# A change to a kernel

A Trainium2 kernel in Tile. Each change is traced through the code before it is run; then its result is given, and at the end why.

## The inputs

From the reference program:

~~~python
D_MODEL = 1024
BATCH = 1
SEQ = 1024
DEPTH = 1
HEAD_DIM = 64
W_FOX = (D_MODEL * 3 // 8) // HEAD_DIM * HEAD_DIM
N_HEADS_FOX = W_FOX // HEAD_DIM
CONV_CH = D_MODEL // 4
W_DIL = D_MODEL - W_FOX - CONV_CH
N_HEADS_DIL = W_DIL // HEAD_DIM
DILATION_PAIRS = ((128, 1), (512, 4), (2048, 16))
CONV_K = 31
FFN_CONV_K = 3
D_FF = ((8 * D_MODEL // 3 + 127) // 128) * 128
Q_BLOCK = 128
EPS = 1e-6
OFF_QA = 0
OFF_KA = OFF_QA + W_FOX
OFF_VA = OFF_KA + W_FOX
OFF_FA = OFF_VA + W_FOX
OFF_QB = OFF_FA + N_HEADS_FOX
OFF_KB = OFF_QB + W_DIL
OFF_VB = OFF_KB + W_DIL
OFF_GV = OFF_VB + W_DIL
OFF_GG = OFF_GV + CONV_CH
N_IN = OFF_GG + CONV_CH
kernel_name = 'hybrid_fox_dilated_conformer_convffn'
_first_inputs = setup_inputs
_narrow_inputs = setup_inputs
~~~

The reference program's inputs, by name, type and shape:

~~~text
x: float32 [1, 1024, 1024]
ln1_g: float32 [1, 1024]
w_in: float32 [1, 1024, 2822]
b_forget: float32 [1, 6]
g_out_fox: float32 [1, 384]
g_out_dil: float32 [1, 384]
conv_w: float32 [1, 31, 256]
conv_b: float32 [1, 256]
cnorm_g: float32 [1, 256]
cnorm_b: float32 [1, 256]
w_o: float32 [1, 1024, 1024]
ln2_g: float32 [1, 1024]
w_up: float32 [1, 1024, 5632]
ffn_conv_w: float32 [1, 3, 5632]
ffn_conv_b: float32 [1, 5632]
w_down: float32 [1, 2816, 1024]
g_final: float32 [1024]
~~~

## The kernel

This version passes the check below.

~~~python
from contextlib import ExitStack, nullcontext
import concourse.bass as bass
import concourse.tile as tile
from concourse import mybir
from concourse._compat import with_exitstack
F32 = mybir.dt.float32
F32R = mybir.dt.float32r
BF16 = mybir.dt.bfloat16
AF = mybir.ActivationFunctionType
ALU = mybir.AluOpType
PSUM = bass.MemoryType.PSUM
P = 128
S = 1024
D = 1024
DT = D // P
NT = S // P
HALF = 512
NFOX = 6
NPAIR = 3
DFF = 2816
NFF = DFF // P
EPS = 1e-6
W0, W1, W2, W3 = 1.0, 0.4, 1.4, 2.0
BIG = 1e30
NOUT1 = 8
N2 = 0
FE = (0, 6, 5, 4)
ORD = (1, 6, 7, 5, 4, 2, 3)
PARTS = ((0, 1, 2), (3, 4, 5), (6, 7, 8))
NPR = 9
SPOS, TPOS = 3, 1
LAST = 2 * NPR
NL = NFF - LAST
C_LN1, C_LN2, C_GF, C_GFOX, C_GDIL = 0, 8, 16, 24, 27
C_CB, C_CNG, C_CNB, C_CW = 30, 32, 34, 36
C_FW = C_CW + 62
C_FB = C_FW + 3 * 44
C_BF = C_FB + 44
N_PAR = C_BF + NFOX
@with_exitstack
def hybrid_trunk(ctx: ExitStack, tc: tile.TileContext, xT, par, win, wvf, wo, wup, wdn,
                 tri, ident, dtab, outT):
    nc = tc.nc
    V, A, G, T = nc.vector, nc.scalar, nc.gpsimd, nc.tensor
    cp = ctx.enter_context(tc.tile_pool(name="cp", bufs=1))
    wp = ctx.enter_context(tc.tile_pool(name="wp", bufs=4))
    ap_ = ctx.enter_context(tc.tile_pool(name="ap", bufs=16))
    dram = ctx.enter_context(tc.tile_pool(name="dram", bufs=1, space=bass.MemoryType.DRAM))
    A.preload_act_table_set("natural_log_exp_and_others")
    prm = cp.tile([P, N_PAR], F32, name="prm")
    onf = cp.tile([P, P], F32, name="onf")
    V.memset(onf, 1.0)
    epst = cp.tile([P, 1], F32, name="epst")
    V.memset(epst, EPS)
    def ln_exp_set():
        tc.keep_in_program_order(A.preload_act_table_set("natural_log_exp_and_others"))
    def col(c):
        return prm[:, c:c + 1]
    def act_tile(name, dt=F32R):
        return ap_.tile([P, S], dt, tag="act", name=name, bufs=16)
    def pair_tile(name, shape=None, dt=F32R):
        return ap_.tile(shape or [P, S], dt, tag="pair", name=name, bufs=8)
    def load_w(src, kt, name, hi_eng=None, lo_eng=None):
        with tc.high_priority():
            raw = wp.tile([P, 4, P], F32, tag="raw", name=f"raw_{name}", bufs=2)
            nc.sync.dma_start(raw[:, 0:kt, :], src)
            hi = wp.tile([P, 4, P], F32R, tag="wh", name=f"wh_{name}", bufs=3)
            lo = wp.tile([P, 4, P], F32R, tag="wl", name=f"wl_{name}", bufs=3)
            if hi_eng is G:
                G.tensor_scalar(hi[:, 0:kt], raw[:, 0:kt], 1.0, 0.0, op0=ALU.mult, op1=ALU.add)
            elif hi_eng is V:
                V.tensor_copy(hi[:, 0:kt], raw[:, 0:kt])
            else:
                A.copy(hi[:, 0:kt], raw[:, 0:kt])
            (lo_eng or G).tensor_sub(lo[:, 0:kt], raw[:, 0:kt], hi[:, 0:kt].bitcast(F32))
        return [(hi[:, j, :], lo[:, j, :]) for j in range(kt)]
    def load_chunk(src, kt, name, **kw):
        w = []
        for k0 in range(0, kt, 4):
            n = min(4, kt - k0)
            w += load_w(src[:, k0:k0 + n, :], n, f"{name}_{k0}", **kw)
        return w
    def mm3(ps, w, x, sl, first, last):
        wh, wl = w
        xh, xl = x
        T.matmul(ps, lhsT=wh, rhs=xh[:, sl], start=first, stop=False)
        T.matmul(ps, lhsT=wh, rhs=xl[:, sl], start=False, stop=False)
        T.matmul(ps, lhsT=wl, rhs=xh[:, sl], start=False, stop=last)
    def mm_gen(ps, ws, xs, sl):
        n = len(ws)
        for i in range(n):
            mm3(ps, ws[i], xs[i], sl, i == 0, i == n - 1)
            yield
    def drain(gen):
        for _ in gen:
            pass
    def mm_all(ps, ws, xs, sl):
        drain(mm_gen(ps, ws, xs, sl))
    def colsum(ps, *srcs):
        for n, o in enumerate(srcs):
            T.matmul(ps, lhsT=onf, rhs=o, start=n == 0, stop=n == len(srcs) - 1)
    def rsqrt(out, ps, n_mean, v, t):
        V.tensor_scalar(v, ps, 1.0 / n_mean, EPS, op0=ALU.mult, op1=ALU.add)
        A.activation(t, v, AF.Ln)
        A.activation(out, t, AF.Exp, scale=-0.5)
        V.tensor_mul(t, out, out)
        V.tensor_mul(t, t, v)
        V.tensor_scalar(t, t, -0.5, 1.5, op0=ALU.mult, op1=ALU.add)
        V.tensor_mul(out, out, t)
    HS = [slice(0, HALF), slice(HALF, S)]
    with ExitStack() as cb_:
        bp = cb_.enter_context(tc.tile_pool(name="bp", bufs=1))
        g1c = bp.tile([P, DT], F32, name="g1c")
        A.dma_start(g1c, par[:, C_LN1:C_LN1 + DT])
        A.dma_start(prm, par)
        idf = bp.tile([P, P], F32, name="idf")
        A.dma_start(idf, ident)
        trf = bp.tile([P, P], F32, name="trf")
        A.dma_start(trf, tri)
        idb = bp.tile([P, P], BF16, name="idb")
        mkb = bp.tile([P, P], BF16, name="mkb")
        ps1 = cb_.enter_context(tc.tile_pool(name="ps1", bufs=2, space=PSUM))
        def sp_tile(name, shape=None, dt=F32):
            return bp.tile(shape or [P, S], dt, tag="sp", name=name, bufs=4)
        def y_tile(name):
            return bp.tile([P, S], F32, tag="y", name=name, bufs=4)
        def mm_ps(name, n=HALF):
            return ps1.tile([P, HALF], F32, tag="mm", name=name, bufs=2)
        def s_ps(name):
            return ps1.tile([P, HALF], F32, tag="s", name=name, bufs=3)
        def pt_ps(name):
            return ps1.tile([P, HALF], F32, tag="pt", name=name, bufs=2)
        def half_rsqrt(out, ps, n_mean, name):
            v = bp.tile([P, HALF], F32, tag="ph", name=f"{name}v", bufs=2)
            t = bp.tile([P, HALF], F32, tag="pl", name=f"{name}t", bufs=2)
            rsqrt(out, ps, n_mean, v, t)
        w_first = [load_chunk(win[c], 8, f"w{c}", hi_eng=G if c == 12 else None) if False else None
                   for c in ()]
        order = (12, 14, 13, 15)
        xs = []
        acc = bp.tile([P, S], F32, tag="cbA", name="xacc", bufs=1)
        wq = [[], []]
        gps = [[mm_ps("gv0a"), mm_ps("gv0b")], [s_ps("gg0a"), s_ps("gg0b")]]
        sq = None
        for k in range(DT):
            xr = sp_tile(f"xr{k}")
            xh, xl = act_tile(f"xh{k}"), act_tile(f"xl{k}")
            parts = HS if k == 0 else [slice(0, S)]
            for n, sl in enumerate(parts):
                with tc.high_priority():
                    nc.sync.dma_start(xr[:, sl], xT[k][:, sl])
                if k in (0, 4):
                    for c in range(2) if k else (n,):
                        wq[c] += load_w(win[order[c]][:, k:k + 4, :], 4, f"w{order[c]}_{k}", hi_eng=G if k else V)
            for sl in parts:
                A.activation(xh[:, sl], xr[:, sl], AF.Identity, scale=g1c[:, k:k + 1])
                V.scalar_tensor_tensor(xl[:, sl], xr[:, sl], g1c[:, k:k + 1], xh[:, sl].bitcast(F32),
                                       op0=ALU.mult, op1=ALU.subtract)
            xs.append((xh, xl))
            for c in range(2):
                for i in range(2):
                    mm3(gps[c][i], wq[c][k], xs[k], HS[i], k == 0, k == DT - 1)
            if k == 0:
                A.activation(acc, xr, AF.Square)
            else:
                if k % 2 == 1:
                    sq = bp.tile([P, 2, S], F32, tag="VS", name=f"sq{k}", bufs=3)
                A.activation(sq[:, k % 2], xr, AF.Square)
                V.tensor_add(acc, acc, sq[:, k % 2])
        r1b = cp.tile([P, S], F32, tag="rb", name="r1b", bufs=1)
        for i in range(2):
            ps = pt_ps(f"r1ps{i}")
            colsum(ps, acc[:, HS[i]])
            half_rsqrt(r1b[:, HS[i]], ps, D, f"r1{i}")
        V.tensor_copy(idb, idf)
        V.tensor_scalar(mkb, trf, -BIG, BIG, op0=ALU.mult, op1=ALU.add)
        r1c = bp.tile([P, NT], F32, name="r1c")
        rps = pt_ps("r1cps")
        for t in range(NT):
            T.transpose(rps[:, 32 * t:32 * t + 32], r1b[0:32, P * t:P * t + P], idf[0:32, 0:32])
        V.tensor_copy(r1c, rps[:, 0:32 * NT].rearrange("p (t c) -> p t c", c=32)[:, :, 0])
        us = [y_tile(f"gv{c}") for c in range(2)]
        gsg = [y_tile(f"gg{c}") for c in range(2)]
        for i in range(2):
            A.copy(us[0][:, HS[i]], gps[0][i])
            V.tensor_copy(gsg[0][:, HS[i]], gps[1][i])
        V.tensor_mul(us[0], us[0], r1b)
        V.tensor_mul(gsg[0], gsg[0], r1b)
        yc = [bp.tile([P, S], F32, tag=f"yc{c}", name=f"yc{c}") for c in range(2)]
        def gates1():
            for dst, wi in ((us[1], 13), (gsg[1], 15)):
                w = load_chunk(win[wi], 8, f"w{wi}")
                for i in range(2):
                    ps = mm_ps(f"g{wi}_{i}")
                    mm_all(ps, w, xs, HS[i])
                    V.tensor_mul(dst[:, HS[i]], ps, r1b[:, HS[i]])
        def gate_mul(c):
            A.activation(gsg[c], gsg[c], AF.Sigmoid)
            ln_exp_set()
            V.tensor_mul(us[c], us[c], gsg[c])
        wv = []
        for g in range(4):
            raw = sp_tile(f"wvr{g}", [P, 2, 390])
            nc.sync.dma_start(raw, wvf[g])
            hi = pair_tile(f"wvh{g}", [P, 2, 390])
            lo = pair_tile(f"wvl{g}", [P, 2, 390])
            A.copy(hi, raw)
            (G if g % 2 else V).tensor_sub(lo, raw, hi.bitcast(F32))
            wv += [(hi[:, j, :], lo[:, j, :]) for j in range(2)]
        fg = bp.tile([P, NT, NFOX], F32, name="fg")
        VS = [bp.tile([P, NT, 4, 64], F32R, tag="VS", name=f"VS{p}", bufs=3) for p in range(NPAIR)]
        for t in range(NT):
            ps = mm_ps(f"vps{t}")
            sl = slice(P * t, P * t + P)
            for k in range(DT):
                (wh, wl), (xh, xl) = wv[k], xs[k]
                T.matmul(ps[:, 0:390], lhsT=xh[:, sl], rhs=wh, start=k == 0, stop=False)
                T.matmul(ps[:, 0:390], lhsT=xh[:, sl], rhs=wl, start=False, stop=False)
                T.matmul(ps[:, 0:390], lhsT=xl[:, sl], rhs=wh, start=False, stop=k == DT - 1)
            vf = bp.tile([P, 390], F32, tag="ev", name=f"vf{t}", bufs=2)
            A.activation(vf, ps[:, 0:390], AF.Identity, scale=r1c[:, t:t + 1])
            for p in range(NPAIR):
                src = vf[:, P * p:P * p + P].rearrange("p (h d) -> p h d", d=64)
                A.copy(VS[p][:, t, 0::3, :], src)
                G.tensor_sub(VS[p][:, t, 1:3, :], src, VS[p][:, t, 0::3, :].bitcast(F32))
            G.tensor_add(fg[:, t, :], vf[:, 384:390], prm[:, C_BF:C_BF + NFOX])
        def proj_q(pr, out):
            QA, QB = pair_tile(f"QA{pr}"), pair_tile(f"QB{pr}")
            out["Q"] = (QA, QB)
            w = load_chunk(win[pr if pr < 3 else pr + 3], 8, f"wq{pr}")
            for i in range(2):
                ps = mm_ps(f"qps{pr}_{i}")
                yield from mm_gen(ps, w, xs, HS[i])
                qs = bp.tile([P, HALF], F32, tag="ev", name=f"qs{pr}_{i}", bufs=2)
                V.scalar_tensor_tensor(qs, ps, -0.125, r1b[:, HS[i]], op0=ALU.mult, op1=ALU.mult)
                h = HS[i]
                A.copy(QA[0:64, h], qs[0:64])
                A.copy(QB[64:128, h], qs[64:128])
                G.tensor_sub(QA[64:128, h], qs[0:64], QA[0:64, h].bitcast(F32))
                G.tensor_sub(QB[0:64, h], qs[64:128], QB[64:128, h].bitcast(F32))
        def proj_k(pr, out):
            KA = pair_tile(f"KA{pr}")
            if pr in (2, 4):
                kk = bp.tile([P, 2, S], F32R, tag="VS", name=f"KBL{pr}", bufs=3)
                KB, KL = kk[:, 0, :], kk[:, 1, :]
            else:
                KB, KL = pair_tile(f"KB{pr}"), pair_tile(f"KL{pr}")
            out["K"], out["KL"] = (KA, KB), KL
            w = load_chunk(win[pr + 3 if pr < 3 else pr + 6], 8, f"wk{pr}")
            for i in range(2):
                ps = mm_ps(f"kps{pr}_{i}")
                for n, _ in enumerate(mm_gen(ps, w, xs, HS[i])):
                    yield
                    if i == 0 and n == 3:
                        out.pop("late", lambda: None)()
                ks = bp.tile([P, HALF], F32, tag="ev", name=f"ks{pr}_{i}", bufs=2)
                V.tensor_mul(ks, ps, r1b[:, HS[i]])
                h = HS[i]
                A.copy(KA[0:64, h], ks[0:64])
                A.copy(KB[64:128, h], ks[64:128])
                G.tensor_scalar(KA[64:128, h], ks[0:64], 1.0, 0.0, op0=ALU.mult, op1=ALU.add)
                G.tensor_scalar(KB[0:64, h], ks[64:128], 1.0, 0.0, op0=ALU.mult, op1=ALU.add)
                V.tensor_sub(KL[0:64, h], ks[0:64], KA[0:64, h].bitcast(F32))
                V.tensor_sub(KL[64:128, h], ks[64:128], KB[64:128, h].bitcast(F32))
        def proj_v(pr, out):
            VSp = bp.tile([P, NT, 4, 64], F32R, tag="VS", name=f"VS{pr}", bufs=3)
            out["V"] = VSp
            w = load_chunk(win[13 + pr], 8, f"wv{pr}")
            vss = []
            def turn_v(i, vs):
                tp = pt_ps(f"vtp{pr}_{i}")
                for j in range(4):
                    T.transpose(tp[:, P * j:P * j + P], vs[:, P * j:P * j + P], idf)
                src = tp.rearrange("p (t h d) -> p t h d", t=4, d=64)
                hi = VSp[:, 4 * i:4 * i + 4, 0::3, :]
                A.copy(hi, src)
                V.tensor_sub(VSp[:, 4 * i:4 * i + 4, 1:3, :], src, hi.bitcast(F32))
            for i in range(2):
                ps = mm_ps(f"vtps{pr}_{i}")
                yield from mm_gen(ps, w, xs, HS[i])
                vs = bp.tile([P, HALF], F32, tag="ev", name=f"vs{pr}_{i}", bufs=2)
                V.tensor_mul(vs, ps, r1b[:, HS[i]])
                if i == 1:
                    turn_v(0, vss[0])
                vss.append(vs)
            out["late"] = lambda: turn_v(1, vss[1])
        def proj(pr, out):
            yield from proj_q(pr, out)
            if pr >= 3:
                yield from proj_v(pr, out)
            else:
                out["V"] = VS[pr]
            yield from proj_k(pr, out)
        def attention(pr, a, bias, fox, y):
            Q, K, KL, VSp = a["Q"], a["K"], a["KL"], a["V"]
            steps = [(i, h) for i in range(NT // 2) for h in range(2)]
            ws = {}
            def scores(n):
                i, h = steps[n]
                ro = slice(64 * h, 64 * h + 64)
                nm = f"{pr}_{i}_{h}"
                ws[n] = []
                for j in range(2):
                    qi = 2 * i + j
                    nk = P * (qi + 1)
                    qsl = slice(P * qi, nk)
                    w = sp_tile(f"w{nm}_{j}")
                    mn = None
                    for c0 in range(0, nk, HALF):
                        m = min(HALF, nk - c0)
                        ks = slice(c0, c0 + m)
                        ps = s_ps(f"s{nm}_{j}_{c0}")
                        diag = fox and c0 + m == nk
                        T.matmul(ps[:, 0:m], lhsT=Q[h][:, qsl], rhs=K[h][:, ks], start=True, stop=False)
                        T.matmul(ps[:, 0:m], lhsT=Q[h][ro, qsl], rhs=KL[ro, ks], start=False, stop=not diag)
                        if diag:
                            T.matmul(ps[:, m - P:m], lhsT=mkb, rhs=idb, start=False, stop=True)
                        m2 = bp.tile([P, 1], F32, tag="mn", name=f"mn{nm}_{j}_{c0}", bufs=8)
                        b = bias[h][:, ks] if fox else bias[h][:, S - nk + c0:S - nk + c0 + m]
                        V.tensor_tensor_reduce(out=w[:, ks], in0=ps[:, 0:m], in1=b, scale=1.0,
                                               scalar=3.0e38 if mn is None else mn,
                                               op0=ALU.add, op1=ALU.min, accum_out=m2)
                        mn = m2
                    den = bp.tile([P, 1], F32, tag="den", name=f"den{nm}_{j}", bufs=4)
                    A.activation(w[:, 0:nk], w[:, 0:nk], AF.Exp, scale=-1.0, bias=mn, accum_out=den)
                    rd = bp.tile([P, 1], F32, tag="rd", name=f"rd{nm}_{j}", bufs=4)
                    V.reciprocal(rd, den)
                    G.tensor_scalar(w[:, 0:nk], w[:, 0:nk], rd, 1.0, op0=ALU.mult, op1=ALU.mult)
                    ws[n].append(w)
                    yield W0 if n < 2 else W1
            def turn(n, m):
                i, h = steps[n]
                nm = f"{pr}_{i}_{h}_{m}"
                blocks = [(2 * m, 0), (2 * m, 1), (2 * m + 1, 0), (2 * m + 1, 1)]
                if m == i:
                    blocks.pop(2)
                pt = pt_ps(f"pt{nm}")
                for b, (kt, j) in enumerate(blocks):
                    T.transpose(pt[:, P * b:P * b + P], ws[n][j][:, P * kt:P * kt + P], idf)
                w = P * len(blocks)
                ph = bp.tile([P, HALF], F32R, tag="ph", name=f"ph{nm}", bufs=2)
                pl = bp.tile([P, HALF], F32R, tag="pl", name=f"pl{nm}", bufs=2)
                A.copy(ph[:, 0:w], pt[:, 0:w])
                V.tensor_sub(pl[:, 0:w], pt[:, 0:w], ph[:, 0:w].bitcast(F32))
                return ph, pl
            def values(n, m, av, phl):
                i, h = steps[n]
                for kk in range(2):
                    kt = 2 * m + kk
                    vt = VSp[:, kt, 2 * h:2 * h + 2, :].rearrange("p f d -> p (f d)")
                    full = m < i or kk == 0
                    o = av[:, 0:256] if full else av[:, P:256]
                    r = slice(256 * kk, 256 * kk + 256 if full else 384)
                    T.matmul(o, lhsT=vt, rhs=phl[0][:, r], start=kt == 0, stop=False)
                    T.matmul(o, lhsT=vt, rhs=phl[1][:, r], start=False, stop=kt == 2 * i + 1)
            yield from scores(0)
            yield from scores(1)
            for n, (i, h) in enumerate(steps):
                ro = slice(64 * h, 64 * h + 64)
                rx = slice(64 - 64 * h, 128 - 64 * h)
                av = ps1.tile([P, 256], F32, tag="av", name=f"av{pr}_{i}_{h}", bufs=1)
                prev = None
                for m in range(i + 1):
                    cur = turn(n, m)
                    yield W2 if n + 2 < len(steps) else W3
                    if prev is not None:
                        values(n, m - 1, av, prev)
                    prev = cur
                if n + 2 < len(steps):
                    yield from scores(n + 2)
                values(n, i, av, prev)
                tmp = bp.tile([P, 256], F32, tag="yt", name=f"yt{pr}_{i}_{h}", bufs=1)
                A.copy(tmp[ro], av[rx])
                V.tensor_add(y[ro, 256 * i:256 * i + 256], av[ro], tmp[ro])
        def mix(main, fill, units):
            due = 0.0
            for weight in main:
                due += weight * units / (4 * W0 + 12 * W1 + 12 * W2 + 8 * W3)
                while due >= 1:
                    due -= 1
                    next(fill, None)
        at = {pr: {} for pr in range(6)}
        def small(name):
            return bp.tile([P, NT * NFOX], F32, name=name)
        fgv = fg.rearrange("p t h -> p (t h)")
        ab, z, t2, pl_ = small("lf_a"), small("lf_z"), small("lf_t"), small("lf_p")
        V.tensor_scalar(ab, fgv, -1.0, None, op0=ALU.mult)
        V.tensor_tensor(ab, ab, fgv, op=ALU.min)
        A.activation(z, ab, AF.Exp)
        V.tensor_scalar(t2, z, 2.0, None, op0=ALU.add)
        V.reciprocal(t2, t2)
        V.tensor_mul(z, z, t2)
        V.tensor_mul(t2, z, z)
        V.tensor_scalar(pl_, t2, 1.0 / 17, None, op0=ALU.mult)
        for n in (15, 13, 11, 9, 7, 5, 3):
            V.scalar_tensor_tensor(pl_, pl_, 1.0 / n, t2, op0=ALU.add, op1=ALU.mult)
        V.scalar_tensor_tensor(pl_, pl_, 1.0, z, op0=ALU.add, op1=ALU.mult)
        V.tensor_scalar(ab, fgv, 0.0, None, op0=ALU.min)
        V.scalar_tensor_tensor(ab, pl_, -2.0, ab, op0=ALU.mult, op1=ALU.add)
        def decay_sums():
            nn = NT * NFOX
            cps = pt_ps("cps")
            T.matmul(cps[:, 0:nn], lhsT=trf, rhs=ab, start=True, stop=False)
            for t in range(NT - 1):
                n = NT - 1 - t
                T.matmul(cps[:, NFOX * (t + 1):nn].rearrange("p (t h) -> p t h", h=NFOX), lhsT=onf,
                         rhs=ab[:, NFOX * t:NFOX * t + NFOX].rearrange("p (o h) -> p o h", o=1)
                         .broadcast_to([P, n, NFOX]), start=False, stop=t == NT - 2)
            csum = small("lf_c")
            V.tensor_copy(csum, cps[:, 0:nn])
            ctp = pt_ps("ctp")
            T.transpose(ctp[0:nn, 0:P], csum, idf)
            ct = bp.tile([nn, P], F32, name="ct")
            V.tensor_copy(ct, ctp[0:nn, 0:P])
            cd = dram.tile([NT, NFOX, P], F32, name="cd")
            nc.sync.dma_start(cd.rearrange("t h s -> (t h) s"), ct)
            return cd
        def decay(h):
            t = cp.tile([P, S], F32, tag="rb2", name=f"cb{h}", bufs=1) if h % 2 else \
                bp.tile([P, S], F32, tag="cbA", name=f"cb{h}", bufs=1)
            src = st["cd"][:, h, :].rearrange("(o t) s -> o t s", o=1)
            nc.sync.dma_start(t.rearrange("p (t s) -> p t s", s=P), src.broadcast_to([P, NT, P]))
            return t
        def conv_taps(c):
            wc, u, y = C_CW + 31 * c, us[c], yc[c]
            V.tensor_scalar(y, u, col(wc + 30), col(C_CB + c), op0=ALU.mult, op1=ALU.add)
            for d in range(1, 31):
                V.scalar_tensor_tensor(y[:, d:], u[:, 0:S - d], col(wc + 30 - d), y[:, d:],
                                       op0=ALU.mult, op1=ALU.add)
        def conv_norm(i):
            if True:
                ps = pt_ps(f"cmu{i}")
                colsum(ps, yc[0][:, HS[i]], yc[1][:, HS[i]])
                for c in range(2):
                    V.scalar_tensor_tensor(yc[c][:, HS[i]], ps, -1.0 / 256, yc[c][:, HS[i]],
                                           op0=ALU.mult, op1=ALU.add)
                q = [bp.tile([P, HALF], F32, tag="ph" if c else "pl", name=f"cq{i}{c}", bufs=2)
                     for c in range(2)]
                for c in range(2):
                    A.activation(q[c], yc[c][:, HS[i]], AF.Square)
                ps = pt_ps(f"cvar{i}")
                colsum(ps, *q)
                rb = bp.tile([P, HALF], F32, tag="ev", name=f"crb{i}", bufs=2)
                half_rsqrt(rb, ps, 256, f"cr{i}")
                for c in range(2):
                    G.tensor_mul(yc[c][:, HS[i]], yc[c][:, HS[i]], rb)
            for c in range(2) if i else ():
                A.activation(yc[c], yc[c], AF.Silu, scale=col(C_CNG + c), bias=col(C_CNB + c))
            if i:
                ln_exp_set()
        def group_norm(ys, i, name, eng):
            q = [bp.tile([P, HALF], F32, tag=("pl", "ph")[c % 2], name=f"{name}q{i}{c}", bufs=2)
                 for c in range(3)]
            for c in range(3):
                A.activation(q[c], ys[c][:, HS[i]], AF.Square)
            for c in range(1, 3):
                eng.tensor_add(q[0], q[0], q[c])
            ps = pt_ps(f"{name}ps{i}")
            colsum(ps, q[0])
            rb = bp.tile([P, HALF], F32, tag="ev", name=f"{name}r{i}", bufs=2)
            half_rsqrt(rb, ps, 384, f"{name}{i}")
            for c in range(3):
                eng.tensor_mul(ys[c][:, HS[i]], ys[c][:, HS[i]], rb)
        dil_tab = None
        yf, yd = [], []
        yhl = [None] * DT
        def split(dst, src, g=None, parts=(slice(0, S),)):
            if yhl[dst] is None:
                yhl[dst] = act_tile(f"yh{dst}"), act_tile(f"yl{dst}")
            h, l = yhl[dst]
            for sl in parts:
                if g is None:
                    A.copy(h[:, sl], src[:, sl])
                    G.tensor_sub(l[:, sl], src[:, sl], h[:, sl].bitcast(F32))
                else:
                    A.activation(h[:, sl], src[:, sl], AF.Identity, scale=col(g))
                    V.scalar_tensor_tensor(l[:, sl], src[:, sl], col(g), h[:, sl].bitcast(F32),
                                           op0=ALU.mult, op1=ALU.subtract)
        x1 = []
        def x1_tile(e):
            x1.append(pair_tile(f"x1_{e}", dt=F32))
            nc.sync.dma_start(x1[e], xT[e])
        CF = (6, 7, 0, 1, 2)
        def out1(e):
            x1_tile(e)
            w = load_chunk(wo[e][:, 6:8], 2, f"woc_{e}") + load_chunk(wo[e][:, 0:3], 3, f"wof_{e}")
            for i in range(2):
                ps = mm_ps(f"oc_{e}_{i}")
                yield from mm_gen(ps, w, [yhl[k] for k in CF], HS[i])
                V.tensor_add(x1[e][:, HS[i]], ps, x1[e][:, HS[i]])
        gate_mul(0)
        gates1()
        gate_mul(1)
        st = {}
        def fill1():
            yield from proj_q(2, at[2])
            conv_norm(0)
            at[2]["V"] = VS[2]
            yield from proj_k(2, at[2])
            conv_norm(1)
        def fill3():
            yield from proj_q(4, at[4])
            group_norm(yf, 0, "rf", G)
            yield from proj_v(4, at[4])
            group_norm(yf, 1, "rf", G)
            yield from proj_k(4, at[4])
        def last_fill():
            for e in range(3):
                yield from out1(e)
        drain(proj_q(0, at[0]))
        st["cd"] = decay_sums()
        at[0]["V"] = VS[0]
        drain(proj_k(0, at[0]))
        for pr in range(6):
            fox = pr < 3
            y = cp.tile([P, S], F32, tag="rb2", name="y4", bufs=1) if pr == 4 else y_tile(f"y{pr}")
            (yf if fox else yd).append(y)
            if fox:
                bias = [decay(2 * pr), decay(2 * pr + 1)]
            elif pr == 3:
                dil_tab = bp.tile([P, S], F32, tag="cbA", name="dil_tab", bufs=1)
                nc.sync.dma_start(dil_tab, dtab)
                bias = [dil_tab, dil_tab]
            if pr == 1:
                fill = fill1()
            elif pr == 3:
                fill = fill3()
            elif pr < 5:
                fill = proj(pr + 1, at[pr + 1])
            else:
                fill = last_fill()
            mix(attention(pr, at[pr], bias, fox, y), fill, (32, 32, 48, 48, 48, 30)[pr])
            drain(fill)
            if pr == 0:
                for c in range(2):
                    conv_taps(c)
            if pr == 4:
                for c in range(2):
                    split(6 + c, yc[c])
                for c in range(3):
                    split(c, yf[c], C_GFOX + c)
        for i in range(2):
            group_norm(yd, i, "rd", V)
            for c in range(3):
                split(3 + c, yd[c], C_GDIL + c, [HS[i]])
        for e in range(3, NOUT1):
            drain(out1(e))
        for e in range(NOUT1, DT):
            x1_tile(e)
    fp = ctx.enter_context(tc.tile_pool(name="fp", bufs=1, reuse_waits="tile"))
    ps2 = ctx.enter_context(tc.tile_pool(name="ps2", bufs=8, space=PSUM, reuse_waits="tile"))
    def bank(name):
        return ps2.tile([P, HALF], F32, tag="up", name=name, bufs=8)
    def cb_tile(name, shape=None, dt=F32):
        return fp.tile(shape or [P, 2, HALF], dt, tag="cb", name=name, bufs=12)
    def hid_tile(tag, name, shape=None, dt=F32R):
        return fp.tile(shape or [P, S], dt, tag="x", name=name, bufs=4)
    def ur_tile(name, shape=None):
        return fp.tile(shape or [P, S], F32, tag="ur", name=name, bufs=2)
    ring = []
    START = "RwwwwRw"
    def raw_tile(name, shape=None):
        ring.append(START[len(ring)] if len(ring) < len(START) else ring[-7])
        if ring[-1] == "R":
            return wp.tile(shape or [P, 4, P], F32, tag="raw", name=name, bufs=2)
        return fp.tile(shape or [P, 4, P], F32, tag="rw2", name=name, bufs=5)
    def load_res(src, kt, name):
        with tc.high_priority():
            raw = fp.tile([P, 4, P], F32, tag="rw2", name=f"raw_{name}", bufs=5)[:, 0:kt]
            nc.sync.dma_start(raw, src)
            t = cb_tile(f"res_{name}", [P, 2, 4, P], F32R)
            hi, lo = t[:, 0, 0:kt], t[:, 1, 0:kt]
            A.copy(hi, raw)
            G.tensor_sub(lo, raw, hi.bitcast(F32))
        return [(hi[:, j, :], lo[:, j, :]) for j in range(kt)]
    tb = [hid_tile("x", f"tb{k}", [P, 2, HALF], F32) for k in range(4)]
    acc2 = ur_tile("acc2")
    sq2 = ur_tile("sq2", [P, 2, HALF])
    r2b = cp.tile([P, S], F32, tag="rb", name="r2b", bufs=1)
    r2vt = cp.tile([P, 2, HALF], F32, tag="rb2", name="r2vt", bufs=1)
    comb = {}
    def half_pair(name, pool, dt=F32):
        if pool == "a":
            return ap_.tile([P, 2, HALF], dt, tag="act", name=name, bufs=16)
        return cb_tile(name, None, dt)
    def comb_tile(b, k, pool):
        comb[b, k] = half_pair(f"{b}_{k}", pool, F32R)
    def comb_split(b, k, src, eng):
        t = comb[b, k]
        A.copy(t[:, 0, :], src)
        eng.tensor_sub(t[:, 1, :], src, t[:, 0, :].bitcast(F32))
    def wsum(j, src=None, n=4):
        if src is None:
            src = {11: wup[j][:, 0:4], 12: wup[j][:, 4:8],
                   21: wup[NFF + j][:, 0:4], 22: wup[NFF + j][:, 4:8]}
        def tile_(name):
            return raw_tile(f"{name}_{j}")[:, 0:n]
        def block(b):
            t = tile_(f"a{b}")
            nc.sync.dma_start(t, src[b])
            return t
        with tc.high_priority() if j not in (0, 1) else nullcontext():
            a11, a21, a22 = block(11), block(21), block(22)
            s1 = tile_("s1")
            V.tensor_add(s1, a21, a22)
            s2 = tile_("s2")
            V.tensor_sub(s2, s1, a11)
            V.tensor_sub(a21, a11, a21)
            a12 = block(12)
            s4 = tile_("s4")
            V.tensor_sub(s4, a12, s2)
        return {1: a11, 2: a12, 3: s4, 4: a22, 5: s1, 6: s2, 7: a21}
    wod = {}
    def out2(e, i):
        ps = bank(f"o2_{e}_{i}")
        if i == 0 and e < 2:
            w = load_chunk(wo[e][:, 3:6], 3, f"od{e}")
        else:
            if e not in wod:
                wod[e] = load_res(wo[e][:, 3:6], 3, f"od{e}")
            w = wod[e]
        mm_all(ps, w, yhl[3:6], HS[i])
        x_ = x1[e][:, HS[i]]
        V.tensor_add(x_, ps, x_)
        q = sq2[:, e % 2, :] if e else acc2[:, HS[i]]
        A.activation(q, x_, AF.Square)
        if 0 < e < DT - 1:
            (V if e > 4 else G).tensor_add(acc2[:, HS[i]], acc2[:, HS[i]], q)
    def norm2(i):
        ps = bank(f"r2ps{i}")
        colsum(ps, acc2[:, HS[i]], sq2[:, 1, :])
        with tc.high_priority():
            rsqrt(r2b[:, HS[i]], ps, D, r2vt[:, 0, :], r2vt[:, 1, :])
    for e in range(DT):
        out2(e, 0)
    ws0 = wsum(0)
    r1w = load_res(wup[1][:, 0:4], 4, "u1a"), load_res(wup[1][:, 4:8], 4, "u1b")
    for b in ("b11", "b21"):
        for k in range(4):
            comb_tile(b, k, "a")
    g1 = [half_pair(f"g1_{k}", "aacc"[k]) for k in range(4)]
    for e in range(DT):
        out2(e, 1)
        if e == N2:
            norm2(0)
        A.activation(g1[e % 4][:, e // 4, :], x1[e][:, HS[1]], AF.Identity, scale=col(C_LN2 + e))
    for r, b in enumerate(("b11", "b21")):
        for k in range(4):
            V.scalar_tensor_tensor(tb[k][:, r, :], x1[4 * r + k][:, HS[0]], col(C_LN2 + 4 * r + k),
                                   r2b[:, HS[0]], op0=ALU.mult, op1=ALU.mult)
            comb_split(b, k, tb[k][:, r, :], G if k % 2 else V)
    PROD = {1: "b11", 2: "b21", 3: "b22", 4: "t4", 5: "t1", 6: "t2", 7: "t3"}
    FULL = slice(0, HALF)
    wcount = [0]
    def wsplit(j, n, t, nk=4):
        with tc.high_priority():
            wcount[0] += 1
            pool, tag, b = (fp, "x", 1) if wcount[0] % 4 == 0 else (wp, "", 3)
            hi = pool.tile([P, 4, P], F32R, tag=f"{tag}wh", name=f"wh{j}_{n}", bufs=b)[:, 0:nk]
            lo = pool.tile([P, 4, P], F32R, tag=f"{tag}wl", name=f"wl{j}_{n}", bufs=b)[:, 0:nk]
            A.copy(hi, t)
            G.tensor_sub(lo, t, hi.bitcast(F32))
        return [(hi[:, k, :], lo[:, k, :]) for k in range(nk)]
    def prod(ps, n, w, late=False, x=None):
        x = x or [comb[PROD[n], k] for k in range(4)]
        x = [(t[:, 0, :], t[:, 1, :]) for t in x]
        if late:
            for k in range(4):
                T.matmul(ps, lhsT=w[k][0], rhs=x[k][0], start=k == 0, stop=False)
                T.matmul(ps, lhsT=w[k][1], rhs=x[k][0], start=False, stop=False)
            for k in range(4):
                T.matmul(ps, lhsT=w[k][0], rhs=x[k][1], start=False, stop=k == 3)
            return
        for k in range(len(w)):
            mm3(ps, w[k], x[k], FULL, k == 0, k == len(w) - 1)
    def early(j, ws, w, then=lambda: None):
        X, X2 = bank(f"x{j}"), bank(f"xx{j}")
        prod(X, 1, w[0])
        then()
        prod(X2, 2, w[1])
        return dict(m={1: X, 2: X2}, ws=ws)
    pre = {0: early(0, ws0, [wsplit(0, n, ws0[n]) for n in (1, 2)], lambda: norm2(1)),
           1: early(1, None, r1w)}
    b11, b21 = [[tb[k][:, r, :] for k in range(4)] for r in range(2)]
    b12, b22 = [[g1[k][:, r, :] for k in range(4)] for r in range(2)]
    g2 = [half_pair(f"g2_{k}", "a") for k in range(4)]
    t3, t2 = [[g2[k][:, r, :] for k in range(4)] for r in range(2)]
    r2h = r2b[:, HS[1]]
    COMB = (("t3", "aacc"), ("t2", "cccc"), ("b22", "cccc"), ("t1", "aaaa"), ("t4", "aacc"))
    for b, pools in COMB:
        for k in range(4):
            comb_tile(b, k, pools[k])
    for k in range(4):
        (G if k % 2 else V).tensor_sub(t3[k], b22[k], b12[k])
    for k in range(4):
        V.tensor_mul(t3[k], t3[k], r2h)
        G.tensor_mul(b22[k], b22[k], r2h)
    for k in range(4):
        V.tensor_add(t2[k], t3[k], b11[k])
        comb_split("t3", k, t3[k], V)
    t1, t4 = b12, b21
    for k in range(4):
        V.tensor_sub(t1[k], b22[k], t2[k])
        G.tensor_sub(t4[k], t2[k], b21[k])
        comb_split("b22", k, b22[k], G)
        comb_split("t2", k, t2[k], V)
    for k in range(4):
        comb_split("t1", k, t1[k], V)
    for k in range(4):
        comb_split("t4", k, t4[k], V if k % 2 else G)
    free = {"a": 0, "c": 0}
    place = {("b11", k): "a" for k in range(4)} | {("b21", k): "a" for k in range(4)}
    for b, pools in COMB:
        place |= {(b, k): pools[k] for k in range(4)}
    def slot_tile(name, shape, dt=F32):
        pool = max(free, key=lambda p: free[p])
        assert free[pool] > 0
        free[pool] -= 1
        if pool == "a":
            return ap_.tile(shape, dt, tag="act", name=name, bufs=16), pool
        return cb_tile(name, shape, dt), pool
    def x_tile(name):
        return fp.tile([P, 2, HALF], F32, tag="x", name=name, bufs=4)
    td = [dram.tile([P, 7, HALF], F32, tag=f"td{p}", name=f"td{p}") for p in range(NPR)]
    hd = [dram.tile([P, S], F32, tag=f"hd{p}", name=f"hd{p}") for p in range(NL)]
    def up(j, pre=None, order=ORD, then=lambda n: None):
        ws = pre["ws"] if pre else wsum(j)
        urg, urv = ur_tile(f"urg{j}"), ur_tile(f"urv{j}")
        sc = cp.tile([P, 2, HALF], F32, tag="rb2", name=f"sc{j}", bufs=1)
        u1, u2 = sc[:, 0, :], sc[:, 1, :]
        h0, h1, g0, g1 = urv[:, HS[0]], urv[:, HS[1]], urg[:, HS[0]], urg[:, HS[1]]
        M = dict(pre["m"]) if pre else {}
        rules = [
            (1, (), lambda: A.copy(u1, M[1])),
            (5, (), lambda: A.copy(h1, M[5])),
            (2, (0,), lambda: V.tensor_add(g0, M[2], u1)),
            (6, (0,), lambda: V.tensor_add(u2, M[6], u1)),
            (7, (3,), lambda: V.tensor_add(h0, M[7], u2)),
            (5, (1, 4), lambda: V.tensor_add(u2, u2, h1)),
            (5, (5,), lambda: V.tensor_add(h1, h1, h0)),
            (4, (6,), lambda: V.tensor_sub(h0, h0, M[4])),
            (3, (5,), lambda: V.tensor_add(g1, M[3], u2)),
        ]
        done = set()
        def evict():
            for n, (m, need, f) in enumerate(rules):
                if n not in done and m in M and done.issuperset(need):
                    f()
                    done.add(n)
        for n in (7, 6, 3, 5, 4) if pre else order:
            w = wsplit(j, n, ws[n])
            M[n] = bank(f"m{n}_{j}")
            prod(M[n], n, w, late=j == 0)
            evict()
            then(n)
            for q in (soon, later):
                if q:
                    q.pop(0)()
        assert len(done) == len(rules)
        gate(j, urg, urv)
    cvs, soon, later = {}, [], []
    def gate(j, urg, urv):
        cg = cp.tile([P, S], F32, tag="rb", name=f"cg{j}", bufs=1)
        cvs[j] = x_tile(f"cv{j}")
        cv = cvs[j].rearrange("p i s -> p (i s)")
        for ur, cc, ch in ((urg, cg, j), (urv, cv, NFF + j)):
            wc = C_FW + 3 * ch
            A.activation(cc, ur, AF.Identity, scale=col(wc + 2), bias=col(C_FB + ch))
            for d in (1, 2):
                V.scalar_tensor_tensor(cc[:, d:], ur[:, 0:S - d], col(wc + 2 - d), cc[:, d:],
                                       op0=ALU.mult, op1=ALU.add)
        def product():
            A.activation(cg, cg, AF.Silu)
            V.tensor_mul(cv, cv, cg)
            if j >= LAST:
                nc.sync.dma_start(hd[j - LAST], cv)
            elif j % 2:
                combine()
        def combine():
            p, b1, b2 = j // 2, cvs.pop(j - 1), cvs.pop(j)
            b11, b12, b21, b22 = b1[:, 0], b1[:, 1], b2[:, 0], b2[:, 1]
            ta, tb = x_tile(f"ta{p}"), x_tile(f"tb{p}")
            t2, t3, t1, t4 = ta[:, 0], ta[:, 1], tb[:, 0], tb[:, 1]
            later.extend([lambda: None] * TPOS + [
                lambda: V.tensor_sub(t3, b22, b12),
                lambda: nc.sync.dma_start(td[p][:, 0, :], b11),
                lambda: (V.tensor_sub(t1, b12, b11), nc.sync.dma_start(td[p][:, 5:7, :], b2)),
                lambda: V.tensor_add(t2, t3, b11),
                lambda: V.tensor_sub(t4, t2, b21),
                lambda: nc.sync.dma_start(td[p][:, 1:3, :], ta),
                lambda: nc.sync.dma_start(td[p][:, 3:5, :], tb),
            ])
        if SPOS is None:
            product()
        else:
            soon.extend([lambda: None] * SPOS + [product])
    hc = {}
    jobs = [(g, n, p) for g in range(len(PARTS)) for n in ORD for p in PARTS[g]]
    loaded = {}
    def feed():
        while jobs and sum(free.values()):
            g, n, p = jobs.pop(0)
            i = ORD.index(n)
            c = (i + 1) // 2
            if (p, c) not in loaded:
                t = loaded[p, c] = x_tile(f"tr{p}_{c}")
                if c:
                    nc.sync.dma_start(t, td[p][:, 2 * c - 1:2 * c + 1, :])
                else:
                    nc.sync.dma_start(t[:, 0], td[p][:, 0, :])
            src = loaded[p, c][:, (i + 1) % 2 if c else 0]
            t, pool = slot_tile(f"hc{p}_{n}", [P, 2, HALF], F32R)
            hc[p, n] = t, pool
            A.copy(t[:, 0, :], src)
            (V if (i + p) % 2 else G).tensor_sub(t[:, 1, :], src, t[:, 0, :].bitcast(F32))
    def release(n):
        for k in range(4):
            free[place[PROD[n], k]] += 1
        feed()
    up(0, pre[0])
    pre[1]["ws"] = wsum(1)
    up(1, pre[1])
    for j in range(2, NFF - 1):
        up(j)
    up(NFF - 1, then=release)
    while soon:
        soon.pop(0)()
    ln_exp_set()
    us_ = [ur_tile(f"u2_{m}", [P, 2, HALF]) for m in range(2)]
    for g, prs in enumerate(PARTS):
        nk = len(prs)
        k0 = 2 * prs[0]
        for m in range(4):
            ka, kb = slice(k0, k0 + nk), slice(k0 + nk, k0 + 2 * nk)
            ws = wsum(f"d{g}_{m}", {11: wdn[m][:, ka], 12: wdn[m][:, kb],
                                    21: wdn[m + 4][:, ka], 22: wdn[m + 4][:, kb]}, nk)
            u2 = us_[m // 2][:, m % 2, :]
            c11, c12, c21, c22 = [x1[m + 4 * r][:, HS[i]] for r in range(2) for i in range(2)]
            for n in ORD:
                w = wsplit(f"d{g}_{m}", n, ws[n], nk)
                ps = bank(f"d{n}_{g}_{m}")
                prod(ps, n, w, x=[hc[p, n][0] for p in prs])
                with tc.high_priority():
                    if n == 1 and g == 0:
                        A.copy(u2, ps)
                    for c in {1: (c11, u2), 2: (c11,), 3: (c12,), 4: (), 5: (c12, c22), 6: (u2,), 7: (c21, c22)}[n]:
                        if (n, g) != (1, 0) or c is not u2:
                            V.tensor_add(c, ps, c)
                    if n == 4:
                        V.tensor_sub(c21, c21, ps)
                if m == 3:
                    for p in prs:
                        free[hc[p, n][1]] += 1
                    feed()
            if g == len(PARTS) - 1:
                for c in (c12, c21, c22):
                    G.tensor_add(c, c, u2)
    def late_tile(name, shape, dt=F32):
        return ap_.tile(shape, dt, tag="act", name=name, bufs=16)
    hlast = []
    for j in range(NL):
        raw = x_tile(f"hr{j}").rearrange("p i s -> p (i s)")
        nc.sync.dma_start(raw, hd[j])
        hh, hl = (slot_tile(f"h{n}{j}", [P, S], F32R)[0] for n in "hl")
        hlast.append((hh, hl))
        for h in HS:
            A.copy(hh[:, h], raw[:, h])
            (G if j % 2 else V).tensor_sub(hl[:, h], raw[:, h], hh[:, h].bitcast(F32))
    wl_ = []
    for e in range(DT):
        wt = slot_tile(f"wl{e}", [P, 2, 4, P], F32R)[0]
        raw = raw_tile(f"rl{e}")[:, 0:NL]
        nc.sync.dma_start(raw, wdn[e][:, LAST:NFF, :])
        A.copy(wt[:, 0, 0:NL], raw)
        (G if e % 2 else V).tensor_sub(wt[:, 1, 0:NL], raw, wt[:, 0, 0:NL].bitcast(F32))
        wl_.append([(wt[:, 0, k, :], wt[:, 1, k, :]) for k in range(NL)])
    QW, QN = 256, S // 256
    def finish(q, fa, sq):
        qsl = slice(QW * q, QW * q + QW)
        ps = bank(f"fps{q}")
        colsum(ps[:, 0:QW], fa[:, 0, :], sq)
        rf_ = fa[:, 1, :]
        rsqrt(rf_, ps[:, 0:QW], D, fa[:, 2, :], fa[:, 3, :])
        for g in range(2):
            o = slot_tile(f"fo{q}_{g}", [P, 4, QW])[0]
            for e4 in range(4):
                x_ = x1[4 * g + e4][:, qsl]
                if e4 < 3 - (g and q == QN - 1):
                    V.scalar_tensor_tensor(o[:, e4, :], x_, col(C_GF + 4 * g + e4), rf_,
                                           op0=ALU.mult, op1=ALU.mult)
                else:
                    G.tensor_mul(o[:, e4, :], x_, rf_)
            nc.sync.dma_start(outT[4 * g:4 * g + 4, :, qsl].rearrange("e p s -> p e s"), o)
    todo = None
    assert sum(free.values()) == 12
    free.update(a=12, c=8)
    for q in range(QN):
        qsl = slice(QW * q, QW * q + QW)
        fa = slot_tile(f"fa{q}", [P, 4, QW])[0]
        fs = slot_tile(f"fs{q}", [P, 4, QW])[0]
        facc = fa[:, 0, :]
        dl = []
        for e in range(DT):
            dl.append(bank(f"dl{q}_{e}"))
            if q == 0:
                for k in range(NL - 1):
                    mm3(dl[e][:, 0:QW], wl_[e][k], hlast[k], qsl, k == 0, False)
        for e in range(DT):
            ps = dl[e][:, 0:QW]
            for k in range(NL - 1 if q == 0 else 0, NL):
                mm3(ps, wl_[e][k], hlast[k], qsl, k == 0, k == NL - 1)
            x_ = x1[e][:, qsl]
            with tc.high_priority() if q == QN - 1 else nullcontext():
                V.tensor_add(x_, ps, x_)
                sq = facc
                if e > 0:
                    sq = fs[:, e % 4, :]
                A.activation(sq, x_, AF.Square)
                if 0 < e < DT - 1:
                    (V if q == QN - 1 and e > 5 else G).tensor_add(facc, facc, sq)
            if e % 4 == 3 or (q, e) == (QN - 1, DT - 2):
                A.activation(x_, x_, AF.Identity, scale=col(C_GF + e))
            if e == FE[q] and todo is not None:
                finish(*todo)
        todo = (q, fa, sq)
    finish(*todo)
def kernel(x, ln1_g, w_in, b_forget, g_out_fox, g_out_dil, conv_w, conv_b, cnorm_g, cnorm_b,
           w_o, ln2_g, w_up, ffn_conv_w, ffn_conv_b, w_down, g_final):
    import numpy as np
    import concourse.bacc as bacc
    from concourse.bass_utils import run_bass_kernel_spmd
    def arr(a):
        return np.asarray(a, dtype=np.float32)
    def cols(v):
        return arr(v).reshape(-1, P).T
    def chunks(w):
        k, n = w.shape
        return np.ascontiguousarray(w.reshape(k // P, P, n // P, P).transpose(2, 1, 0, 3))
    wi = arr(w_in)[0]
    blocks = [wi[:, 0:384], wi[:, 384:768], wi[:, 1158:1542], wi[:, 1542:1926],
              wi[:, 2310:2566], wi[:, 2566:2822], wi[:, 1926:2310]]
    win = chunks(np.concatenate(blocks, axis=1))
    wvf = np.ascontiguousarray(wi[:, 768:1158].reshape(4, 2, P, 390).transpose(0, 2, 1, 3))
    wo = chunks(arr(w_o)[0])
    wup = chunks(arr(w_up)[0])
    wdn = chunks(arr(w_down)[0])
    order = [2 * p + r for g in PARTS for r in range(2) for p in g] + list(range(LAST, NFF))
    wdn = np.ascontiguousarray(wdn[:, :, order, :])
    par = np.concatenate([
        cols(ln1_g), cols(ln2_g), cols(g_final), cols(g_out_fox), cols(g_out_dil),
        cols(conv_b), cols(cnorm_g), cols(cnorm_b),
        arr(conv_w)[0].T.reshape(2, P, 31).transpose(1, 0, 2).reshape(P, 62),
        arr(ffn_conv_w)[0].T.reshape(44, P, 3).transpose(1, 0, 2).reshape(P, 132),
        cols(ffn_conv_b),
        np.broadcast_to(arr(b_forget)[0], (P, NFOX)),
    ], axis=1)
    xT = np.ascontiguousarray(arr(x)[0].T.reshape(DT, P, S))
    idx = np.arange(P)
    tri = (idx[:, None] <= idx[None, :]).astype(np.float32)
    delta = (S - P) + idx[:, None] - np.arange(S)[None, :]
    mult = ((delta >= 0) & (delta <= 128)).astype(np.int64) \
        + ((delta >= 0) & (delta <= 512) & (delta % 4 == 0)) \
        + ((delta >= 0) & (delta <= 2048) & (delta % 16 == 0))
    dtab = np.where(mult > 0, -np.log(np.maximum(mult, 1)), BIG).astype(np.float32)
    ins = dict(xT=xT, par=np.ascontiguousarray(par), win=win, wvf=wvf, wo=wo, wup=wup, wdn=wdn,
               tri=tri, ident=np.eye(P, dtype=np.float32), dtab=dtab)
    nc = bacc.Bacc("TRN2", target_bir_lowering=False, num_devices=1)
    aps = {k: nc.dram_tensor(f"in_{k}", v.shape, F32, kind="ExternalInput").ap() for k, v in ins.items()}
    aps["outT"] = nc.dram_tensor("outT", (DT, P, S), F32, kind="ExternalOutput").ap()
    with tile.TileContext(nc) as tc:
        hybrid_trunk(tc, **aps)
    r = run_bass_kernel_spmd(nc, [{f"in_{k}": v for k, v in ins.items()}], core_ids=[0])
    return np.ascontiguousarray(r.results[0]["outT"].reshape(D, S).T).reshape(1, S, D)
~~~

## The check

Each version is built for the chip and then run in the instruction-level simulator with its race detector on. The run must end, and the outputs must be finite and agree with the reference within bounds. A version can fail by a data race, a semaphore race, a deadlock, NaN or inf, wrong values, a read of memory that it has not written, or a refusal by the build. The simulator fills memory that was never written with NaN and refuses most reads of bytes that still belong to an earlier tile. Tile gives a tile its slot at its first write; tiles of one tag take their slots in the order in which the code first writes them, while other ready work may be reordered; a deadlock over slots is found when the kernel is built. The race detector takes semaphore waits and drains, with what follows from them, as order. Queue order serves between TensorE's matmuls and transposes, except in the row-tile case below; on another engine it does not order a compute instruction's write after an earlier compute instruction's read, whatever the distance. It also counts as data races, when nothing orders them, two engines on one PSUM bank and 32-partition quadrant, reads included; two matmuls from different row tiles of one tiling mode into one bank and quadrant; and two Pool instructions in which different Q7 cores both read or both write the same 16 partitions, the cores being counted from each operand's start partition. A wait on an engine's compute instruction covers its earlier compute instructions. Most reads of SBUF or PSUM bytes last written under another tensor's name are refused, padding included.

## Change 1, to the kernel above

~~~diff
--- before.py
+++ after.py
@@ -28,7 +28,7 @@
 ORD = (1, 6, 7, 5, 4, 2, 3)
 PARTS = ((0, 1, 2), (3, 4, 5), (6, 7, 8))
 NPR = 9
-SPOS, TPOS = 3, 1
+SPOS, TPOS = 3, 2
 LAST = 2 * NPR
 NL = NFF - LAST
 C_LN1, C_LN2, C_GF, C_GFOX, C_GDIL = 0, 8, 16, 24, 27
~~~

### Trace

1. The diff has one hunk. `SPOS, TPOS = 3, 1` becomes `3, 2`. `SPOS` is unchanged. `TPOS` is read only in `combine()`, as the count of no-ops put in front of seven closures in `later`. The buffers touched are pool `fp` tag "x" (`bufs=4`: `cv{j}`, `ta{p}`, `tb{p}`, later `tr`, `hr`) and the DRAM tiles `td{p}`. No shape, PSUM bank or explicit semaphore changes.

2. How the queues pop. In `up`, each product ends with `for q in (soon, later): if q: q.pop(0)()`. There are 7 trips for j >= 2 and 5 for j = 0, 1. `gate(j)` runs after the trips and puts three no-ops and `product` in `soon`. `gate(0)` fills it; up(1) pops no-ops at trips 0 to 2 and product(0) at trip 3, and j=0 is even, so no combine. `gate(1)` refills it; up(2) pops product(1) at trip 3, which calls `combine()` with p=0, b1=cv0, b2=cv1. The same trip then pops the first entry of `later`.

3. Schedule before the change (TPOS=1), p=0. In up(2), trip 3 pops the no-op, trip 4 issues t3 (writes `ta0[:,1]`), trip 5 stores b11, and trip 6 issues `V.tensor_sub(t1, b12, b11)` (first write of `tb0`) and the b2 store. Then `gate(2)` writes cv2 first. In up(3), trips 0 to 3 issue t2, t4, the ta store and the tb store. First-write order: cv0, cv1, ta0, tb0, cv2.

4. Schedule after the change. In up(2), trips 3 and 4 pop no-ops, trip 5 issues t3, and trip 6 stores b11. Then `gate(2)` runs `A.activation(cc, ur, AF.Identity, ...)`, the first write of cv2. In up(3), trip 0 issues t1 and the b2 store, trip 1 t2, trip 2 t4, trip 3 the ta store, trip 4 the tb store. First-write order: cv0, cv1, ta0, cv2, tb0.

5. Question: does the old order fit in four slots? cv0, cv1, ta0, tb0 fill them and cv2 waits. The accessors of cv0 are t3, the b11 store, t1 and t2. Later in the code as it stands, t2 writes only `ta0[:,0]`, which already has its slot, so the scheduler can place it ahead of the waiting cv2 write. cv0 is freed and cv2 proceeds. This closes for the old order, and shows that its margin was exactly those four slots.

6. Question: does the new order fit? The earlier `tb{k}` tiles of tag "x" from the combination stage have readers (`t2`, `t4`, the splits) that do not depend on these tiles, so they can go. Then cv0, cv1, ta0 and cv2 take all four slots, and tb0 needs one of them at t1. Each holder in turn:
 - cv0 is read by t1 itself (`b12 - b11`), which writes tb0, so it cannot be released first.
 - cv1 is read by t4 (`t2 - b21`), whose output is `tb[:, 1]`, in tb0.
 - ta0 holds t2, which t4 reads; same dependence.
 - cv2 is held for `combine` of p=1, whose t3, t1 and stores read it. That t3 also reads cv3, and cv3 is first written in `gate(3)`, after tb0 in tag order; ta1 comes later still.
 All four releases lie behind the first write of tb0.

7. Could reordering rescue it? Moving t1 ahead of the cv2 write would, but tiles of one tag take slots in the code's first-write order, so tb0 stays behind cv2. Nor does t2 running early help: cv0 still has t1 as a pending accessor. The pool has `reuse_waits="tile"`, and no line releases part of a tile; t1 and t4 are accessors of whole tiles. The cycle stands, and every odd j would meet it.

8. Remaining places. The count of `later` is 9 entries: four are popped in up(j+1) (trips 3 to 6) and five in up(j+2) (trips 0 to 4). It is empty after trip 4 of up(j+2), and the next combine comes at trip 3 of up(j+3), so entries do not pile up. For the last pair, j=17, the stores finish in up(19), before `feed()` runs in the last `up`, so `td` is written before `tr` reads it. The data arithmetic keeps its order: t3, t1, t2, t4, then the stores of ta and tb. No fault is added there.

9. Weighing: the only fault found is the slot cycle on tag "x" at p=0, where tb0 waits for cv0, cv1, ta0 or cv2 and each of them waits on tb0. It is certain on every schedule that keeps the tag order, and it arises while slots are assigned, before any simulated value exists. The forecast is a deadlock found when the kernel is built.

Verdict before the run: it deadlocks (chance of passing: 3 in 100).

### Result

The version deadlocked.

~~~text
DeadlockException: Deadlock detected!
Tile tb0_6525 (needed by I-6626, InstTensorTensor from kernel.py::787) is waiting for a slot of tag 'x' of pool 'fp' (bufs=4); all of that tag's slots are held by cv0_6301, cv1_6423, cv2_6583, ta0_6524.
Tile urg4_6767 (needed by I-6883, InstTensorTensor from kernel.py::736) is waiting for a slot of tag 'ur' of pool 'fp' (bufs=2); all of that tag's slots are held by urv3_6606, urv4_6768.
Tile sc5_6929 (needed by I-6947, InstTensorCopy from kernel.py::734) is waiting for a slot of tag 'rb2' of pool 'cp' (bufs=1); all of that tag's slots are held by sc4_6769.
Tile wh6_5_7146 (needed by I-7148, InstTensorCopy from kernel.py::661) is waiting for a slot of tag 'xwh' of pool 'fp' (bufs=1); all of that tag's slots are held by wh5_3_7048.
Tile a12_7_7245 (needed by I-7246, InstDMACopy from kernel.py::600) is waiting for a slot of tag 'raw' of pool 'wp' (bufs=2); all of that tag's slots are held by a11_7_7234, a12_6_7085.
Tile m3_5_7052 (needed by I-7053, InstMatmult from kernel.py::86) is waiting for a slot of tag 'up' of pool 'ps2' (bufs=8); all of that tag's slots are held by m1_5_6934, m2_4_6870, m2_5_7034, m3_4_6889, m4_5_7015, m5_5_6992, m6_5_6954, m7_5_6973.
Tile wh6_4_7170 (needed by I-7172, InstTensorCopy from kernel.py::661) is waiting for a slot of tag 'wh' of pool 'wp' (bufs=3); all of that tag's slots are held by wh6_1_7092, wh6_6_7110, wh6_7_7128.
Tile s1_7_7240 (needed by I-7241, InstTensorTensor from kernel.py::605) is waiting for a slot of tag 'rw2' of pool 'fp' (bufs=5); all of that tag's slots are held by a21_7_7236, a22_6_7078, a22_7_7238, s1_6_7080, s4_6_7087.
If the tiles on a line above must be live at the same time, raise bufs= for their tag or give some of them another tag.
  line 970, in kernel: with tile.TileContext(nc) as tc:
~~~

## Trying a fix

Step 6 found it: the message's first line has tb0_6525, needed by I-6626 (t1), facing bufs=4 held by cv0_6301, cv1_6423, cv2_6583 and ta0_6524. The repair must first write tb0 before gate(2) while TPOS stays 2, so t1 and the b11 store trade places.

~~~diff
--- before.py
+++ after.py
@@ -784,6 +784,6 @@
             later.extend([lambda: None] * TPOS + [
                 lambda: V.tensor_sub(t3, b22, b12),
+                lambda: (V.tensor_sub(t1, b12, b11), nc.sync.dma_start(td[p][:, 5:7, :], b2)),
                 lambda: nc.sync.dma_start(td[p][:, 0, :], b11),
-                lambda: (V.tensor_sub(t1, b12, b11), nc.sync.dma_start(td[p][:, 5:7, :], b2)),
                 lambda: V.tensor_add(t2, t3, b11),
                 lambda: V.tensor_sub(t4, t2, b21),
~~~

In up(2), trip 5 now issues t3 and trip 6 t1, so tag x is written in the order cv0, cv1, ta0, tb0, cv2. cv2 waits for cv0, whose remaining readers, the b11 store and t2, need no new slot and can go ahead. All nine entries still drain by trip 4 of up(j+2). The remaining risk is that t2 and the store, now in trips 1 and 0 of up(3), lengthen the wait on cv2 and urv2; it looks small. Chance of passing: 88 in 100.

The patched version passed the check.

The run confirms that issuing t1 before `gate(2)` ends the cycle; the patched version was not run on a chip. The patch cures the fault for the check. It gives up the delay of t1 and the `b2` store, which stay at trip 6, while the `b11` store comes two trips later than in the kernel at the top. "The repair must first write tb0 before gate(2)" is too strong: the message also offers more `bufs` or another tag.

## Why change 1 failed

The rule that slots of one tag go in the code's first-write order is stated with the check, as is that Tile gives a slot at the first write. A tile that waits can get its slot only if all the remaining uses of some holder need neither that tile nor a tile of its tag that is first written after it. With `TPOS` 1, t1 fell at trip 6 of `up(2)`, before `gate(2)`, and that order protected the same lines.

On a chip. The build stops while the instructions are being ordered, so no program exists and nothing reaches a chip.

The trace in hindsight. The forecast was right, and by the reported cause. Steps 4 and 6 decided it.

Step 7 is false in "every odd j would meet it". `product` combines only below `LAST` = 18, so j = 19 and 21 have no pair. For j = 17 the fourth holder would be cv18, which `product` stores to `hd` and which needs no tb8, so that cycle would not close. The cycle fits j = 1 to 15, eight pairs; the build stopped at the first. Step 6 says that the `stores` of p=1 read cv2; only the `b11` store does, and t2 reads it too, which leaves the step's conclusion as it is.

The result settles step 7's question whether reordering could rescue t1 as the change left it: it did not.

To carry over. When a change delays deferred work that first-writes a tile, list the first writes of that tag in code order across the loop boundary. Then check that, with all `bufs` slots taken, some holder can be released without the tile that waits and without any tile of that tag first written after it.
